# A change to a kernel

A Trainium2 kernel in Tile. Each change is traced through the code before it is run; then its result is given, and at the end why.

## The inputs

From the reference program:

~~~python
D_MODEL = 1024
BATCH = 1
SEQ = 2048
DEPTH = 1
HEAD_DIM = 64
N_HEADS = D_MODEL // HEAD_DIM
N_SB_HEADS = N_HEADS // 2
N_CA_HEADS = N_HEADS - N_SB_HEADS
D_SB = N_SB_HEADS * HEAD_DIM
D_CA = N_CA_HEADS * HEAD_DIM
D_IN = 3 * D_SB + 3 * D_CA
D_FF = 4 * D_MODEL
CHUNK = 64
LEFT_CHUNKS = 8
BAND = (LEFT_CHUNKS + 1) * CHUNK
REL_CLIP = 128
N_REL = 2 * REL_CLIP + 1
Q_BLOCK = 128
EPS = 1e-6
NEG_INF = -1e30
kernel_name = "hybrid_stickbreak_chunkrel_adaln_encoder"
_drawn_inputs = setup_inputs
def setup_inputs(seed: int = 0) -> dict:
    key = jax.random.key(seed)
    ks = jax.random.split(key, 16)
    f32 = jnp.float32
    x = jax.random.normal(ks[0], (BATCH, SEQ, D_MODEL), f32)
    c = jax.random.normal(ks[1], (BATCH, D_MODEL), f32)
    g_norm1 = 1.0 + 0.01 * jax.random.normal(ks[2], (DEPTH, D_MODEL), f32)
    w_in = jax.random.normal(ks[3], (DEPTH, D_MODEL, D_IN), f32) * D_MODEL ** -0.5
    g_q = 1.0 + 0.01 * jax.random.normal(ks[4], (DEPTH, HEAD_DIM), f32)
    g_k = 1.0 + 0.01 * jax.random.normal(ks[5], (DEPTH, HEAD_DIM), f32)
    rel_bias = 0.1 * jax.random.normal(ks[6], (DEPTH, N_CA_HEADS, N_REL), f32)
    w_o = jax.random.normal(ks[7], (DEPTH, D_MODEL, D_MODEL), f32) * D_MODEL ** -0.5
    g_norm2 = 1.0 + 0.01 * jax.random.normal(ks[8], (DEPTH, D_MODEL), f32)
    w1 = jax.random.normal(ks[9], (DEPTH, D_MODEL, D_FF), f32) * D_MODEL ** -0.5
    w2 = jax.random.normal(ks[10], (DEPTH, D_FF, D_MODEL), f32) * D_FF ** -0.5
    w_ada = jax.random.normal(ks[11], (DEPTH, D_MODEL, 6 * D_MODEL), f32) * (0.5 * D_MODEL ** -0.5)
    b_ada = 0.01 * jax.random.normal(ks[12], (DEPTH, 6 * D_MODEL), f32)
    return {"x": x, "c": c, "g_norm1": g_norm1, "w_in": w_in, "g_q": g_q, "g_k": g_k,
            "rel_bias": rel_bias, "w_o": w_o, "g_norm2": g_norm2, "w1": w1, "w2": w2,
            "w_ada": w_ada, "b_ada": b_ada}
def setup_inputs(seed=0):
    import zlib
    import numpy as np
    out = dict(_drawn_inputs(seed))
    spreads = {}
    factors = {'g_norm1': 8.0, 'g_q': 8.0, 'g_k': 8.0, 'rel_bias': 8.0, 'g_norm2': 8.0, 'b_ada': 3.443}
    for name, (base, spread) in spreads.items():
        noise = np.random.default_rng([zlib.crc32(name.encode()), seed]).standard_normal(out[name].shape)
        drawn = base * np.exp(spread * noise) if base else spread * noise
        out[name] = __import__('jax').numpy.asarray(drawn.astype(out[name].dtype))
    for name, factor in factors.items():
        out[name] = (out[name] * factor).astype(out[name].dtype)
    return out
~~~

## The kernel

This version passes the check below. Parts that the changes do not touch are left out, as marked.

~~~python
from contextlib import ExitStack
from itertools import product
import concourse.bass as bass
import concourse.tile as tile
from concourse import mybir
from concourse.masks import make_identity
from concourse._compat import with_exitstack
F32 = mybir.dt.float32
F32R = mybir.dt.float32r
BF16 = mybir.dt.bfloat16
AF = mybir.ActivationFunctionType
ALU = mybir.AluOpType
# ... lines 13 to 15 left out
P = 128
S = 2048
D = 1024
HD = 64
NH = 8
DFF = 4096
KT = D // P
TB = 512
NTB = S // TB
CW = 256
# ... lines 26 to 33 left out
class Banks:
    def __init__(self, *homes):
        self.homes = list(homes)
    def tile(self, shape, dtype, tag, name):
        pl, tag, bufs = self.homes.pop(0)
        self.homes.append((pl, tag, bufs))
        return pl.tile(shape, dtype, tag=tag, name=name, bufs=bufs)
class Later:
    def __init__(self):
        self.jobs = []
    def add(self, ticks, job):
        self.jobs.append([ticks, job])
# ... lines 46 to 56 left out
def encoder_kernel(ctx, tc, xT, c, g1, g2, w_in, w_rest, gqk, bias, w_o, w1, w2, w_ada, b_ada, out):
    nc = tc.nc
    act, dve, pool, sp = nc.scalar, nc.vector, nc.gpsimd, nc.sync
    pe = Ordered(tc, nc.tensor)
    osp = Ordered(tc, nc.sync)
    WIN = 640
    cpool = ctx.enter_context(tc.tile_pool(name="cpool", bufs=1))
    dram = ctx.enter_context(tc.tile_pool(name="dram", bufs=1, space=DRAM))
    rp = ctx.enter_context(tc.tile_pool(name="rp", bufs=2))
    rows = {}
    ring = ctx.enter_context(tc.tile_pool(name="ring", bufs=3))
    padr = ctx.enter_context(tc.tile_pool(name="padr", bufs=1, side="right"))
    padr.tile([P, 56], F32, tag="pad", name="padr")
    pz = ctx.enter_context(tc.tile_pool(name="pz", bufs=4, space=PSUM))
    zb, db = (pz, "z", 4), (pz, "ps", 2)
    dense = Banks(db)
    hx = ctx.enter_context(ExitStack())
    hxp = hx.enter_context(tc.tile_pool(name="hxp", bufs=KT))
    def scratch(name, shape, *counts):
        return {i: dram.tile(shape, F32, name=name + "_".join(map(str, i))) for i in product(*map(range, counts))}
    scr_q = scratch("scr_q", [P, 2, TB], 2, NTB, NH // 2)
    scr_k = scratch("scr_k", [2, P, TB], 2, NTB, NH // 2)
    scr_v = scratch("scr_v", [NH // 2, P, TB // P, 2 * HD], 2, NTB, 2)
    scr_m = scratch("scr_m", [P, 2, TB], NTB, KT)
    scr_x = scratch("scr_x", [P, TB], NTB, KT)
    scr_w = scratch("scr_w", [P, KT, 2, CW], 12)
    scr_wo = scratch("scr_wo", [P, 2, KT, P], KT)
    scr_b = scratch("scr_b", [P, WIN], NH)
# ... lines 85 to 91 left out
    mhalf = cpool.tile([P, 2 * NH], F32, name="mhalf")
# ... lines 93 to 102 left out
    def column(tag):
        small[tag].append(small[tag].pop(0))
# ... lines 105 to 116 left out
    def norm_sums(pl, src, tg, eng=None):
        acc = pl.tile([P, TB], F32, tag="nsa", name=f"nsa{tg}")
        for k in range(KT):
            x = src(k)
            if k == 0:
                act.activation(acc, x, AF.Square)
                continue
            sq = pl.tile([P, TB], F32, tag="nsq", name=f"nsq{tg}_{k}")
            act.activation(sq, x, AF.Square)
            (eng or dve).tensor_tensor(acc, acc, sq, op=ALU.add)
        return acc
    def norm_sum(pp, acc, tg):
        pv = pp.tile([P, TB], F32, tag="ps", name=f"pv{tg}")
        for i in range(4):
            pe.matmul(pv[:, i : i + 1], acc[:, i * P : (i + 1) * P], ones[:, 0:1], start=True, stop=True)
# ... lines 132 to 136 left out
    def norm_rstd(pl, pp, acc, tg, meanwhile=None):
        v = norm_mean(pl, norm_sum(pp, acc, tg), tg)
# ... lines 139 to 155 left out
    def norm_apply(which, x, k, dst, pl, tg):
# ... lines 157 to 159 left out
        act.activation(x, x, AF.Identity, scale=a, bias=b)
# ... lines 161 to 165 left out
    def store_qk(kind, ca, ps, st, pair, tb, g=None):
# ... lines 167 to 171 left out
        at = (ca, tb, pair)
        sp.dma_start(scr_k[at].rearrange("l d t -> d l t") if kind else scr_q[at], st.bitcast(F32))
    def store_v(ca, ps, pl, hf, tb, t2, nm):
        sv = pl.tile([P, 4, 2, 2, HD], F32R, tag="st", name=f"sv{nm}")
        split(sv[:, :, :, 0, :], sv[:, :, :, 1, :], ps.rearrange("p (t h d) -> p h t d", t=2, d=HD))
        sp.dma_start(
            scr_v[ca, tb, hf][:, :, 2 * t2 : 2 * t2 + 2, :].rearrange("h p t e -> p h (t e)"),
# ... lines 179 to 181 left out
    def residual(g, n, ps, xr):
        dve.scalar_tensor_tensor(xr, ps, mod[:, 2 * KT + n : 2 * KT + n + 1], xr, op0=ALU.mult, op1=ALU.add)
        stores.append(lambda: sp.dma_start(scr_x[g, n], xr))
    def load_residual(g, n, pl):
        xr = temp(f"xr{g}_{n}") if drain else pl.tile([P, TB], F32, tag="xr", name=f"xr{g}_{n}")
        sp.dma_start(xr, xT[n * P : (n + 1) * P, g * TB : (g + 1) * TB])
# ... lines 188 to 190 left out
    pa, er = ctx.enter_context(ExitStack()), ctx.enter_context(ExitStack())
    if True:
        xp = er.enter_context(tc.tile_pool(name="xp", bufs=KT + 2, side="right"))
        adaw = er.enter_context(tc.tile_pool(name="adaw", bufs=4, side="right"))
        hp = er.enter_context(tc.tile_pool(name="hp", bufs=1, side="right"))
        np_ = pa.enter_context(tc.tile_pool(name="np_", bufs=2))
        padn = pa.enter_context(tc.tile_pool(name="padn", bufs=1))
        padn.tile([P, 32], F32, tag="pad", name="padn")
        stp = pa.enter_context(tc.tile_pool(name="stp", bufs=6))
        wp = pa.enter_context(tc.tile_pool(name="wp", bufs=WT))
        ppc = er.enter_context(tc.tile_pool(name="ppC", bufs=1, space=PSUM))
# ... lines 202 to 209 left out
        def ada(j):
            wa = adaw.tile([P, D], F32, tag="wa", name=f"wa{j}")
            sp.dma_start(wa, w_ada[j * P : (j + 1) * P, :])
# ... lines 213 to 217 left out
        def load_raw(key, m, q=None):
            p = key[1]
            if p < 4:
                raws[key, 0] = ring.tile([P, KT, CW], F32, tag="r8", name=f"wr{key[0]}_{p}")
                src = w_in[p]
            else:
                raws[key, m] = ring.tile([P, KT // 2, TB], F32, tag="r8", name=f"wr{key[0]}_{p}_{m}")
                src = w_rest[p // 2 - 2][:, m * KT // 2 : (m + 1) * KT // 2, :]
            (q or sp).dma_start(raws[key, m], src)
# ... lines 227 to 231 left out
        def weight_parts(key, m):
            f, p = key
            w = w_tile(f"{f}_{p}_{m}")
            wts.setdefault(key, []).append(w)
# ... lines 236 to 244 left out
            if f == 0 and p in VALS:
                for c in range(2):
                    behind.add(
                        2 + m // 4,
                        lambda c=c: sp.dma_start(
# ... lines 250 to 268 left out
        def project(key, tb, ht, last):
# ... lines 270 to 288 left out
            kind, ca = piece // 2 % 3, piece // 6
            qh = []
            for tt in range(4):
# ... lines 292 to 301 left out
                if kind == 2:
                    if tt % 2 == 0:
                        svs = [
                            stp.tile([P, NH // 2, 2, 2, HD], F32R, tag="st", name=f"sv{nm}_{tt}_{hf}") for hf in range(2)
                        ]
                    for hf, sv in enumerate(svs):
                        half = ps[:, hf * CW : (hf + 1) * CW].rearrange("p (h d) -> p h d", d=HD)
                        split(sv[:, :, tt % 2, 0, :], sv[:, :, tt % 2, 1, :], half)
                        if tt % 2:
                            sp.dma_start(
                                scr_v[ca, tb, hf][:, :, tt - 1 : tt + 1, :].rearrange("h p t e -> p h (t e)"),
# ... lines 313 to 316 left out
                sq = np_.tile([P, TB], F32, tag="nsq", name=f"csq{nm}_{tt}")
                act.activation(sq, ps, AF.Square)
                v = np_.tile([P, NH], F32, tag="cv", name=f"cv{nm}_{tt}")
                dve.tensor_reduce(v, sq.rearrange("p (h d) -> p h d", d=HD), axis=AX.X, op=ALU.add)
                dve.tensor_scalar(v, v, 1.0 / HD, EPS, op0=ALU.mult, op1=ALU.add)
                y = np_.tile([P, NH], F32, tag="cy", name=f"cy{nm}_{tt}")
                t = np_.tile([P, NH], F32, tag="ct", name=f"ct{nm}_{tt}")
                rsqrt(y, v, t)
                def scale(tt=tt, ps=ps, y=y):
                    q = stp.tile([P, TB], F32, tag="qh", name=f"qh{nm}_{tt}", bufs=6)
                    qh.append(q)
                    dve.tensor_tensor(
                        q.rearrange("p (h d) -> p h d", d=HD), ps.rearrange("p (h d) -> p h d", d=HD),
                        y.unsqueeze(2).to_broadcast([P, NH, HD]), op=ALU.mult,
                    )
                scales.append([0, scale])
# ... lines 333 to 341 left out
        def prepare_wo(n):
            raw = stp.tile([P, KT, P], F32, tag="bg", name=f"wo{n}", bufs=2)
            sp.dma_start(raw, w_o[n])
            def rest():
                hi, lo = (stp.tile([P, KT, P], F32R, tag="st", name=f"wo{x}{n}") for x in "hl")
                split(hi, lo, raw)
                for l, w in enumerate((hi, lo)):
                    sp.dma_start(scr_wo[n,][:, l, :, :], w.bitcast(F32))
            behind.add(4, rest)
        def prepare_bias(h):
            b = stp.tile([P, WIN], F32, tag="bg", name=f"b{h}", bufs=2)
            sp.dma_start(b, bias[h])
            def rest():
                pool.memset(b[0:HD, WIN - HD :], NEG)
                pool.memset(b[HD:P, 0:HD], NEG)
                sp.dma_start(scr_b[h,], b)
            behind.add(4, rest)
        xts, hts = {}, {}
# ... lines 360 to 368 left out
        def load_x(tb, q=None):
            xts[tb] = []
            for k in range(KT):
                xt = xp.tile([P, TB], F32, tag="xt", name=f"xt{tb}_{k}")
                (q or sp).dma_start(xt, xT[k * P : (k + 1) * P, tb * TB : (tb + 1) * TB])
                xts[tb].append(xt)
        def start_norm(tb, wait, more):
            tg = f"a{tb}"
            acc = norm_sums(np_, lambda k: xts[tb][k], tg)
            def second():
                dg = norm_rstd(np_, pq, acc, tg)
# ... lines 380 to 385 left out
        def end_norm(tb, ht=None, half=None):
            if ht is not None:
                hts[tb] = ht
            ht = hts[tb]
            for k, x in enumerate(xts[tb]):
# ... lines 391 to 393 left out
                act.activation(ht[k][:, 0, :], x, AF.Identity, bias=b)
# ... lines 395 to 411 left out
        def load_first(k):
            if k % 2 == 0:
                wraw.append(ring.tile([P, 2, 3, CW], F32, tag="r8", name=f"wf{k}"))
# ... lines 415 to 421 left out
        def first_scale(k):
            g = gcol[:, 0, k : k + 1]
            act.activation(aff[:, 0, k : k + 1], mod[:, KT + k : KT + k + 1], AF.Identity, scale=g, bias=g)
# ... lines 425 to 439 left out
        acc = norm_sums(np_, lambda k: xts[3][k], "a3")
        hts[3] = h_tile(3)
        wide = hp.tile([P, KT, 2, 2, CW], F32R, tag="hp", name="wide")
        w2s = [four(w_tile(f"first_{m}")) for m in range(4)]
        pss = [b.tile([P, TB], F32, tag="ps", name=f"pq{p}_3_{n}") for b, (p, n) in zip((pp, pp, pq) * 2, product(first, range(2)))]
        def first_w(k):
            wr = wraw[k // 2][:, k % 2]
            split(w2s[k // 2][:, k % 2, 0], w2s[k // 2][:, k % 2, 1], wr[:, 2, :], pool)
            split(wide[:, k, 0, :, :], wide[:, k, 1, :, :], wr[:, 0:2, :], pool)
# ... lines 449 to 454 left out
        def first_parts(k):
            x, b, (hi, lo) = xts[3][k], mod[:, k : k + 1], (hts[3][k][:, l, :] for l in range(2))
            act.activation(hi, x, AF.Identity, bias=b)
            dve.scalar_tensor_tensor(lo, x, b, hi.bitcast(F32), op0=ALU.add, op1=ALU.subtract)
        v = norm_mean(np_, norm_sum(pq, acc, "a3"), "a3")
# ... lines 460 to 486 left out
        for k in range(KT):
# ... lines 488 to 491 left out
            if k > 1:
                norm_apply(0, xts[3][k], k, hts[3], np_, "a3")
# ... lines 494 to 509 left out
            for m, p in enumerate(first):
                hi, lo = [w2s[k // 2][:, k % 2, l] if p == 2 else wide[:, k, l, p] for l in range(2)]
                for n in range(2):
                    cl = slice(n * P, (n + 1) * P)
                    mm3(
                        pss[2 * m + n], hi[:, cl], lo[:, cl], hts[3][k][:, 0, :], hts[3][k][:, 1, :],
# ... lines 516 to 518 left out
        sp = osp
# ... lines 520 to 525 left out
        for i in range(NH):
# ... lines 527 to 530 left out
        def hook(job, n):
            if (job, n) == ((0, 3, 3), 1):
                dve.tensor_scalar_mul(gqk_s[:, 0:1], gqk_sb[:, 0:1], 0.125)
                dve.tensor_copy(gqk_s[:, 1:2], gqk_sb[:, 1:2])
                for p in range(2):
                    sp.dma_start(scr_w[p,], wide[:, :, :, p, :].bitcast(F32))
# ... lines 537 to 555 left out
            if (job, n) == ((1, 6, 0), 1):
                sp.dma_start(scr_h, whole[0].bitcast(F32))
        def run_job(n):
            nonlocal credit
# ... lines 560 to 565 left out
            bank = project(key, t, hts[t], last)
# ... lines 567 to 570 left out
                norms.tick()
                later.tick()
                credit += (2.4 if key[0] else 1.65) if key[1] > 3 else 1.0 * key[0]
                while todo and credit > 0:
                    cost, job = todo.pop(0)
                    job()
                    credit -= cost
            for _ in bank:
                pass
            assert not coming
        for n in range(len(jobs) - 1):
            run_job(n)
        for _, job in todo:
            job()
        todo.clear()
        behind.flush()
        affine(1)
    er.close()
    ph = ctx.enter_context(ExitStack())
    if True:
        kp0 = ph.enter_context(tc.tile_pool(name="kp0", bufs=3, side="right"))
        zp = ph.enter_context(tc.tile_pool(name="zp", bufs=5, side="right"))
        zw = ph.enter_context(tc.tile_pool(name="zw", bufs=12, side="right"))
        ppo = ctx.enter_context(tc.tile_pool(name="ppo", bufs=2, space=PSUM))
        ab = (ppo, "acc", 2)
        held = kp0.tile([P, TB], F32, tag="held", name="held", bufs=1)
        pool.memset(held, 0.0)
        pool.affine_select(
            out=held[:, :P], in_=held[:, :P], pattern=[[1, P]], base=0, channel_multiplier=-1,
            compare_op=ALU.is_gt, fill=1.0,
        )
        ldq = osp
        sp = nc.sync
        def load_q(ca, h, g):
            q = kp0.tile([P, 2, TB], F32R, tag="q", name=f"q{ca}_{h}_{g}")
            r = (h % 2) * HD
# ... lines 607 to 635 stand in the diff
            if u.h % 2:
                soon.append(lambda: total(u, o, tmp))
        def total(u, o, tmp):
            pool.tensor_tensor(o, o, tmp, op=ALU.add)
            soon.append(lambda: soon.append(lambda: keep(u, o)))
        def keep(u, o):
            os = op.tile([P, 2, TB], F32R, tag="os", name=f"os{u.nm}", bufs=1)
            split(os[:, 0, :], os[:, 1, :], o, pool)
            q = act if u is units[-1] else sp
            q.dma_start(scr_m[u.g, u.ca * 4 + u.h // 2], os.bitcast(F32))
            pairs[u.g] += 1
            if pairs[u.g] == KT and u.g > 0:
                filler.append(Filler(outproj, u.g))
        pend = {}
        pairs = [0] * NTB
        class Unit:
            def __init__(self, h, g, first, last):
                self.h, self.g, self.first, self.last = h, g, first, last
                self.nm = f"{self.ca}_{h}_{g}"
                self.ws = []
                self.wt = {}
            def transposes(self, j):
                nm = f"{self.nm}_{j}"
                wt = pz.tile([P, TB], F32, tag="z", name=f"wt{nm}")
                for kb, q0, q1, at in self.banks[j]:
                    for n, qi in enumerate(range(q0, q1), at):
                        pe.transpose(wt[:, n * P : (n + 1) * P], self.weights(qi, kb), ident)
                self.wt[j] = wt
            def parts(self, j):
                nm = f"{self.nm}_{j}"
                wt = self.wt[j]
                wh = wtp.tile([P, TB], F32R, tag="wth", name=f"wth{nm}")
                wl = wtp.tile([P, TB], F32R, tag="wtl", name=f"wtl{nm}")
                n = P * sum(q1 - q0 for _, q0, q1, _ in self.banks[j])
                split(wh[:, :n], wl[:, :n], wt[:, :n])
                self.wt[j] = wh, wl
            def values(self, j):
                if j == 0 and self.first:
                    pend["acc"] = ppo.tile([P, TB], F32, tag="acc", name=f"acc{self.nm}")
                self.acc = pend["acc"]
                w = self.wt.pop(j)
                end = self.last and j == len(self.banks) - 1
                for m, (kb, q0, q1, at) in enumerate(self.banks[j]):
# ... lines 679 to 685 stand in the diff
                    soon.append(lambda: finish(self))
        DIAG = [[(3, 0, 4, 0)], [(2, 0, 3, 0), (0, 0, 1, 3)], [(1, 0, 2, 0)]]
        class SB(Unit):
            ca = 0
            def __init__(self, h, g, c):
                self.c = c
                super().__init__(h, g, c == g, c == NTB - 1)
                self.nm += f"_{c}"
                self.diag = c == g
                self.weight = 0.7 if self.diag else 1.0
                if self.diag:
                    self.banks = DIAG
                else:
                    self.banks = [[(kb, 0, 4, 0)] for kb in (3, 2, 1, 0)]
            def load(self):
                if self.first:
                    pend["q"] = load_q(0, self.h, self.g)
                    pend["last"] = [None] * 4
# ... lines 704 to 717 stand in the diff
                n = TB - c0
                self.z = z = pz.tile([P, TB], F32, tag="z", name=f"z{nm}")
                qs = slice(qi * P, (qi + 1) * P)
                pe.matmul(z[:, :n], self.q[:, 0, qs], self.k[:, c0:], start=True, stop=False)
                pe.matmul(z[:, :n], self.q[:, 1, qs], self.k[:, c0:], start=False, stop=True)
            def soft1(self, qi):
                nm = f"{self.nm}_{qi}"
                c0 = qi * P if self.diag else 0
                n = TB - c0
                z = self.z
                b = zw.tile([P, TB], F32, tag="w", name=f"b{nm}")
                pt = zp.tile([P, TB + 1], F32, tag="p", name=f"p{nm}")
                act.activation(z[:, :n], z[:, :n], AF.Sigmoid, scale=-0.125)
                before = ones[:, 0:1] if self.diag else self.carry[qi]
                pool.tensor_copy(pt[:, 0:1], before)
                if self.diag:
                    dve.tensor_tensor_scan(pt[:, 1 : n + 1], z[:, :n], held[:, :n], 1.0, op0=ALU.mult, op1=ALU.max)
                else:
                    dve.tensor_tensor_scan(
                        pt[:, 1 : n + 1], z[:, :n], zero.to_broadcast([P, n]), before, op0=ALU.mult, op1=ALU.add
                    )
                pool.tensor_tensor(b[:, :n], pt[:, :n], pt[:, 1 : n + 1], op=ALU.subtract)
                self.carry[qi] = pt[:, n : n + 1]
                self.ws.append((b, c0))
            def soft2(self, qi):
                pass
            def weights(self, qi, kb):
                w, c0 = self.ws[qi]
                return w[:, kb * P - c0 : (kb + 1) * P - c0]
        class CA(Unit):
            ca = 1
            def __init__(self, h, g):
                super().__init__(h, g, True, True)
                self.weight = 0.9 * (1 if g < NTB - 1 else 0.55)
                self.nk = min(2 * TB, S - g * TB)
                if self.nk == TB:
                    self.banks = DIAG
                else:
# ... lines 756 to 775 stand in the diff
            def scores(self, qi):
                nm = f"{self.nm}_{qi}"
                n, hn = self.size(qi)
                if qi == 0 and n > hn:
                    self.tails = pz.tile([P, TB], F32, tag="z", name=f"ct{nm}")
                    for i in range(STEPS):
                        t = self.tails[:, i * P : (i + 1) * P]
                        ks = slice(i * P + TB, i * P + WIN)
                        for l in range(2):
                            pe.matmul(t, self.q[:, l, i * P : (i + 1) * P], self.k[:, ks], start=l == 0, stop=l == 1)
                self.z = z = pz.tile([P, TB], F32, tag="z", name=f"cz{nm}")
                ks = slice(qi * P, qi * P + hn)
                for l in range(2):
                    pe.matmul(z[:, :hn], self.q[:, l, qi * P : (qi + 1) * P], self.k[:, ks], start=l == 0, stop=l == 1)
            def tail(self, qi):
                nm = f"{self.nm}_{qi}"
                n, hn = self.size(qi)
                s = zp.tile([P, WIN], F32, tag="p", name=f"s{nm}")
                m = 3e38
                if n > hn:
                    m = column("m0")
                    t = self.tails[:, qi * P : (qi + 1) * P]
                    dve.tensor_tensor_reduce(s[:, hn:n], t, self.bt[:, hn:n], -1.0, 3e38, ALU.add, ALU.min, m)
                self.sm[qi] = (s, m)
            def soft1(self, qi):
                nm = f"{self.nm}_{qi}"
                n, hn = self.size(qi)
                if qi == 0:
                    self.sm = {}
                    self.tail(0)
                self.s, m = self.sm.pop(qi)
                self.m = column("m1")
                dve.tensor_tensor_reduce(
                    self.s[:, :hn], self.z[:, :hn], self.bt[:, :hn], -1.0, m, ALU.add, ALU.min, self.m
                )
                if qi < STEPS - 1:
                    self.tail(qi + 1)
            def soft2(self, qi):
                nm = f"{self.nm}_{qi}"
                n = min(WIN, self.nk - qi * P)
                e = zw.tile([P, WIN], F32, tag="w", name=f"e{nm}")
                l = column("l")
                r = column("r")
                act.activation(e[:, :n], self.s[:, :n], AF.Exp, bias=self.m, scale=-1.0, accum_out=l)
                self.ws.append(e)
# ... lines 821 to 823 left out
                first.append(scale)
            def weights(self, qi, kb):
                return self.ws[qi][:, (kb - qi) * P : (kb - qi + 1) * P]
# ... lines 827 to 829 left out
        class Filler:
            def __init__(self, make, *x):
                self.tiles, self.firsts, self.got = [], [], []
                self.gen = make(self, *x)
                self.src = next(self.gen)
            def weight(self):
                if self.firsts:
                    self.got.append(self.firsts.pop(0)())
            def weights(self):
                while self.firsts:
                    self.weight()
                return self.got
            def fetch(self, n):
                while len(self.tiles) < n:
                    pl = (hx2, hxp, hxp)[turn[0] % 3]
                    turn[0] += 1
                    for k in range(len(self.tiles), len(self.tiles) + KT // 2):
                        t = pl.tile([P, 2, TB], F32R, tag="hx", name=f"fx{turn[0]}_{k}")
                        sp.dma_start(t.bitcast(F32), self.src(k))
                        self.tiles.append(t)
            def ahead(self):
                if self.src:
                    self.fetch(KT // 2)
            def moving(self):
                if self.src:
                    self.fetch(KT)
                return self.tiles
        def fill_qkv(self, tb, ht, pieces):
            def load(piece, i):
                w = ring.tile([P, KT // 2, 2, CW], F32R, tag="r8", name=f"fw{tb}_{piece}_{i}")
                sp.dma_start(w.bitcast(F32), scr_w[piece,][:, i * 4 : i * 4 + 4, :, :])
# ... lines 861 to 867 left out
            for n, piece in enumerate(pieces):
                grp, hf = divmod(piece, 2)
                w, nxt = nxt, []
                for j in range(2):
# ... lines 872 to 876 left out
                    for tt in range(last + 1):
                        tl = slice((2 * j + tt) * P, (2 * j + tt + 1) * P)
                        for k in range(KT):
                            if j and tt == last and k in (0, 4):
                                if n + 1 < len(pieces):
                                    nxt.append(load(pieces[n + 1], k // 4))
# ... lines 883 to 893 left out
                    def keep(grp=grp, hf=hf, j=j, ps=ps, nm=nm, piece=piece):
# ... lines 895 to 898 left out
                        else:
                            st = fp.tile([P, 4, 2, 2, HD], F32R, tag="st", name=f"sv{nm}")
                            src, hi, lo = ps.rearrange("p (t h d) -> p h t d", t=2, d=HD), st[:, :, :, 0, :], st[:, :, :, 1, :]
                            home = scr_v[grp // 3, tb, hf][:, :, 2 * j : 2 * j + 2, :].rearrange("h p t e -> p h (t e)")
                        act.copy(hi, src)
                        st2 = st if grp < 2 else st.rearrange("p h t l d -> p h (t l d)")
                        def rest(lo=lo, src=src, hi=hi, home=home, st2=st2, got=(piece, tb) if j else None):
                            dve.tensor_tensor(lo, src, hi.bitcast(F32), op=ALU.subtract)
                            sp.dma_start(home, st2.bitcast(F32))
                            if got:
                                have.add(got)
                        second.append(rest)
                    yield keep
        def outproj(self, g):
            def load(n):
                w = ring.tile([P, 2, KT, P], F32R, tag="r8", name=f"ow{g}_{n}")
                sp.dma_start(w.bitcast(F32), scr_wo[n,])
                return w
            self.firsts = [lambda n=n: load(n) for n in range(2)]
            yield lambda k: scr_m[g, k]
            mx = self.moving()
            ws = self.weights()
            rx = load_residual(g, 0, xrp)
            yield "wait"
            for n in range(KT):
                w, xr = ws.pop(0), rx
                if g == 1:
                    resident[n] = w
                if n + 2 < KT:
                    ws.append(load(n + 2))
                elif g > 1:
                    yield "weight"
                if n + 1 < KT:
                    rx = load_residual(g, n + 1, xrp)
                else:
                    yield "ahead"
                ps = dense.tile([P, TB], F32, tag="ps", name=f"po{g}_{n}")
                for k in range(KT):
                    for i, (l, m) in enumerate(((0, 0), (0, 1), (1, 0))):
                        pe.matmul(
                            ps, w[:, l, k, :], mx[k][:, m, :], start=k == 0 and i == 0, stop=k == KT - 1 and i == 2
                        )
                        yield 1.0
                yield lambda n=n, ps=ps, xr=xr: finish_row(g, n, ps, xr)
        def finish_row(g, n, ps, xr):
            residual(g, n, ps, xr)
            if g < 2 and drain:
                return
            stores.pop()()
# ... lines 948 to 954 stand in the diff
            def add(sq):
                pool.tensor_tensor(rows[g], rows[g], sq, op=ALU.add)
                if n == KT - 1:
                    later.add(3, second)
            def second():
                pv = norm_sum(dense, rows[g], f"m{g}")
                def mean():
                    v = norm_mean(op, pv, f"m{g}")
                    y = op.tile([P, 4], F32, tag="ny", name=f"nym{g}")
                    rsqrt(y, v, op.tile([P, 4], F32, tag="nt", name=f"ntm{g}"))
                    later.add(3, lambda: spread(y))
                later.add(2, mean)
            def spread(y):
                dg = norm_diag(op, y, f"m{g}")
                later.add(2, lambda: third(dg))
            def third(dg):
                pr = dense.tile([P, TB], F32, tag="ps", name=f"prm{g}")
                for i in range(4):
                    pe.matmul(pr[:, i * P : (i + 1) * P], ones, dg[:, i, :], start=True, stop=True)
                later.add(1, lambda: dve.tensor_copy(rows[g], pr))
            if n == 0:
                rows[g] = rp.tile([P, TB], F32, tag="r", name=f"r{g}")
            soon.append(square)
        LAG = 8
        STEPS = 4
        AVLAG = 3
        CAP = 5
# ... lines 982 to 993 stand in the diff
        rest = 0
        late, soon, first, second = [], [], [], []
        def fill(part, more=0):
            nonlocal credit, rest, work, weight
            credit = min(credit, CAP) + part * (work - credit) / (weight * 0.95) + more
            weight -= part
            rest = max(0, rest - 1)
            while credit >= 1 and filler and not rest:
                got = next(filler[0].gen, None)
                if got is None:
                    filler.pop(0)
                elif got == "ahead":
                    for f in filler[1:2]:
                        f.ahead()
                elif got == "weight":
                    for f in filler[1:2]:
                        f.weight()
                elif callable(got):
                    soon.append(got)
                    rest = 1
                elif got in RESTS:
                    rest = RESTS[got]
                else:
                    credit -= got
                    work -= got
        def force(f):
            got = next(f.gen, None)
            if callable(got):
# ... lines 1022 to 1027 stand in the diff
                    later.flush()
                    for job in soon:
                        job()
                    soon.clear()
                    while second:
                        second.pop(0)()
                    force(filler[0])
# ... lines 1035 to 1041 stand in the diff
        run_job(len(jobs) - 1)
        units[0].scores(0)
        later.flush()
# ... lines 1045 to 1051 stand in the diff
        fp = ph.enter_context(tc.tile_pool(name="fp", bufs=3))
        wtp = ph.enter_context(tc.tile_pool(name="wtp", bufs=4))
        ldq = sp
        steps = [(u, st) for u in units for st in range(STEPS)]
        for i in range(len(steps) + LAG):
# ... lines 1057 to 1065 stand in the diff
            soon.clear()
            js = []
            if back is not None:
                nb = len(back.banks)
                js = range(nb * bs // STEPS, nb * (bs + 1) // STEPS)
            for j in js:
                back.transposes(j)
            turned = front is not None and i and front.ca != steps[i - 1][0].ca
            if front is not None and not turned:
                front.soft1(fs)
            while first:
                first.pop(0)()
            while second:
                second.pop(0)()
            for j in js:
                back.parts(j)
                late.append((back, j))
            if turned:
                front.soft1(fs)
            if front is not None:
                front.soft2(fs)
            for job in done:
                if turned:
                    later.add(3, job)
                else:
                    job()
            while len(late) > AVLAG:
                value(*late.pop(0))
            if i + 1 < len(steps):
                u, st = steps[i + 1]
                u.scores(st)
            fill(front.weight if front else 0.6, 6 if turned else 0)
            later.tick()
        for u, j in late:
            value(u, j)
        while soon:
# ... lines 1102 to 1105 left out
    sp = osp
    drain.append(True)
    ph.close()
# ... lines 1109 to 1113 left out
    pm = ctx.enter_context(ExitStack())
    if True:
        opp = pm.enter_context(tc.tile_pool(name="opp", bufs=8, side="right"))
        tp = pm.enter_context(tc.tile_pool(name="tp", bufs=7, side="right"))
        spare = pm.enter_context(tc.tile_pool(name="spare", bufs=1, side="right"))
        accp = pm.enter_context(tc.tile_pool(name="accp", bufs=12, side="right"))
        hop = {k: pm.enter_context(tc.tile_pool(name=f"hop{k}", bufs=1, side="right")) for k in range(2)}
        np2 = pm.enter_context(tc.tile_pool(name="np2", bufs=2, side="right"))
        pp = Banks(zb, zb, ab, db, zb, zb, ab, db)
        def operand(src, nm, eng=None, dst=None):
# ... lines 1124 to 1127 left out
        def raw_pair(shape, dtype, name):
            homes.append(homes.pop(0))
            return homes[-1].tile(shape, dtype, tag="r8", name=name)
# ... lines 1131 to 1140 left out
        def at(n, job):
            jobs.setdefault(n, []).append(job)
        hops = {}
        def norm2(tb, step):
            acc = rp.tile([P, TB], F32, tag="r", name=f"r{tb}")
            xs = {}
            def load(k):
                xs[k] = temp(f"xn{tb}_{k}")
                sp.dma_start(xs[k], scr_x[tb, k])
            def add(k):
                x = xs.pop(k)
                act.activation(x if k else acc, x, AF.Square)
                if k:
                    dve.tensor_tensor(acc, acc, x, op=ALU.add)
            def second():
                dg = norm_rstd(np2, pp, acc, f"m{tb}")
                def third():
# ... lines 1158 to 1160 left out
                    dve.tensor_copy(acc, pr)
                    rows[tb] = acc
                later.add(2, third)
            for k in range(KT):
                at(step + k, lambda k=k: load(k))
                at(step + k + 4, lambda k=k: add(k))
            at(step + KT + 4, lambda: later.add(2, second))
        def right_blocks(mb, k, home):
            y = {}
            tiles = [(nm, 2 * mb + tb, k + HK * kk) for nm, tb, kk in (("11", 1, 0), ("12", 0, 0), ("21", 1, 1), ("22", 0, 1))]
            def load():
                for nm, tb, kk in tiles:
                    y[nm] = home(f"y{mb}_{k}_{nm}")
                    sp.dma_start(y[nm], scr_x[tb, kk])
# ... lines 1175 to 1181 left out
            def scale():
                for nm, tb, kk in tiles:
                    dve.tensor_tensor(y[nm], y[nm], rows[tb], op=ALU.mult)
                    act.activation(
                        y[nm], y[nm], AF.Identity, scale=aff[:, 1, kk : kk + 1], bias=mod[:, 3 * KT + kk : 3 * KT + kk + 1]
# ... lines 1187 to 1214 left out
        class First(Step):
# ... lines 1216 to 1226 left out
            def load(self):
                d, j = First.pair.setdefault((self.mb, self.j), {}), self.j
                if not d:
                    t = raw_pair([P, 2, KT, P], F32, f"w1_{self.mb}_{j}")
                    for s in range(2):
                        d[s] = t[:, s]
                        sp.dma_start(d[s], w1[2 * j + s])
# ... lines 1234 to 1296 left out
            def keep(self, i, src):
                sp.dma_start(scr_hid[self.mb, i, self.j // 2][:, self.j % 2, :], src)
        def second_sums(j, step):
            t = []
            def load():
                t.append(raw_pair([P, 2, 2, TB], F32, f"w2s_{j}"))
                for s in range(2):
                    sp.dma_start(t[0][:, s].rearrange("p r n -> p (r n)"), w2[2 * j + s])
            def out(i, dst, a, b, op):
                tile = {nm: t[0][:, s, r, :] for nm, s, r in (("11", 0, 0), ("21", 0, 1), ("12", 1, 0), ("22", 1, 1))}
                column_sum(dve, tile[dst], tile[a], tile[b], op)
                sp.dma_start(scr_s[i - 1 if i < 7 else 0, j // 2][:, j % 2, :], tile[dst])
            at(step - (6 if j else 0), load)
            sums = ((5, "22", "21", "22", ALU.add), (7, "21", "11", "21", ALU.subtract))
            sums += ((6, "11", "22", "11", ALU.subtract), (3, "12", "12", "11", ALU.subtract))
            for n, x in enumerate(sums):
                at(step + n + (0 if j else 4), lambda x=x: out(*x))
        class Second(Step):
# ... lines 1315 to 1318 left out
            def load(self):
# ... lines 1320 to 1322 left out
                sp.dma_start(h, scr_hid[mb, i, j // 2])
                if i in (1, 2, 4):
                    r, s = {1: (0, 0), 2: (0, 1), 4: (1, 1)}[i]
                    for q in range(2):
                        sp.dma_start(w[:, q, :], w2[2 * (j + q) + s][:, r * TB : (r + 1) * TB])
                else:
                    sp.dma_start(w, scr_s[i - 1 if i < 7 else 0, j // 2])
# ... lines 1330 to 1353 left out
            def load_base(self):
                i, d = self.i, Second.whole
                for n in range(HK):
                    d["x", n] = temp(f"x{self.nm}_{n}")
                    sp.dma_start(d["x", n], scr_x[2 * self.mb + (i in (2, 4)), n + HK * (i in (7, 4))])
# ... lines 1359 to 1363 left out
            def out(self, n, ps):
# ... lines 1365 to 1381 left out
                sp.dma_start(out[nn * P : (nn + 1) * P, tb * TB : (tb + 1) * TB], x)
        class Mixed(Step):
            parts = {}
            def __init__(self, g, n, at):
                self.g, self.n = g, n
                self.tiles = 0 if at else KT
                self.frees = KT if at == KT - 1 else 0
            def fetch(self, *ks):
                for k in range(*ks):
                    m = Mixed.parts[k] = opp.tile([P, 2, TB], F32R, tag="op", name=f"opm{self.g}_{k}")
                    sp.dma_start(m.bitcast(F32), scr_m[self.g, k])
            def load(self):
                g, n = self.g, self.n
                self.w = resident.pop(n, None)
                if self.w is None:
                    self.w = ring.tile([P, 2, KT, P], F32R, tag="r8", name=f"wo{g}_{n}")
                    sp.dma_start(self.w.bitcast(F32), scr_wo[n,])
            def load_row(self):
                g, n = self.g, self.n
                self.xr = kept(f"xr{g}_{n}")
                sp.dma_start(self.xr, xT[n * P : (n + 1) * P, g * TB : (g + 1) * TB])
# ... lines 1403 to 1418 left out
        for mb in (1, 0):
            begin = len(steps)
            steps += [First(mb, j, i) for j in range(NP) for i in PRODUCTS]
            for j in range(NP):
# ... lines 1423 to 1425 left out
                if j > mb:
                    at(begin + max(7 * j - 13, 2 if mb else -6), f.load)
                    at(begin + 7 * j - 9, f.fetch)
            if not mb:
                at(begin - 8, steps[begin].load)
            if mb:
# ... lines 1432 to 1434 left out
                for k in range(HK):
                    begins = end + 16 + 10 * k
                    for n, job in zip((0, 5, 7, 9), right_blocks(0, k, temp)):
                        at(begins + n, job)
            steps += [Second(mb, i, j) for i in PRODUCTS for j in range(NP)]
            for n in range(begin + 7 * NP, len(steps), 2):
                at(n - (12 if n == begin + 7 * NP else 7), steps[n].load)
# ... lines 1442 to 1445 left out
        left = filler.pop(0)
# ... lines 1447 to 1467 left out
        hx.close()
        hop.update({k: pm.enter_context(tc.tile_pool(name=f"hop{k}", bufs=1)) for k in (2, 3)})
# ... lines 1470 to 1474 left out
        for n, now in enumerate(pieces):
            for k, m in now:
                at(n, lambda k=k, m=m: some(k, m))
# ... lines 1478 to 1489 left out
                firsts = spare.tile([P, 2, 2, TB], F32R, tag="r8", name="opr")
# ... lines 1491 to 1497 left out
def _lay_out(i):
# ... lines 1499 to 1501 left out
    return {
# ... lines 1503 to 1509 left out
        "bias": i["rel_bias"][0][:, rel],
# ... lines 1511 to 1532 left out
~~~

## The check

Each version is built for the chip and then run in the instruction-level simulator with its race detector on. The run must end, and the outputs must be finite and agree with the reference within bounds. A version can fail by a data race, a semaphore race, a deadlock, NaN or inf, wrong values, a read of memory that it has not written, or a refusal by the build. The simulator fills memory that was never written with NaN and refuses most reads of bytes that still belong to an earlier tile. Tile gives a tile its slot at its first write; tiles of one tag take their slots in the order in which the code first writes them, while other ready work may be reordered; a deadlock over slots is found when the kernel is built. The race detector takes semaphore waits and drains, with what follows from them, as order. Queue order serves between TensorE's matmuls and transposes, except in the row-tile case below; on another engine it does not order a compute instruction's write after an earlier compute instruction's read, whatever the distance. It also counts as data races, when nothing orders them, two engines on one PSUM bank and 32-partition quadrant, reads included; two matmuls from different row tiles of one tiling mode into one bank and quadrant; and two Pool instructions in which different Q7 cores both read or both write the same 16 partitions, the cores being counted from each operand's start partition. A wait on an engine's compute instruction covers its earlier compute instructions. Most reads of SBUF or PSUM bytes last written under another tensor's name are refused, padding included.

## Change 1, to the kernel above

~~~diff
--- before.py
+++ after.py
@@ -607,29 +607,23 @@
             for dup in range(2):
                 ldq.dma_start(q[dup * HD : (dup + 1) * HD, :, :].bitcast(F32), scr_q[ca, g, h // 2][r : r + HD])
             return q
-        def load_k(ca, h, tb, n, nm):
-            k = (kp1 if ca else kp0).tile([P, n * TB], F32R, tag=f"k{ca}", name=f"k{ca}_{h}_{nm}")
+        def load_k(ca, h, tb, n, k, at=0):
             r = (h % 2) * HD
             for i in range(n):
                 for l in range(2):
                     ldq.dma_start(
-                        k[l * HD : (l + 1) * HD, i * TB : (i + 1) * TB].bitcast(F32),
+                        k[l * HD : (l + 1) * HD, (at + i) * TB : (at + i + 1) * TB].bitcast(F32),
                         scr_k[ca, tb + i, h // 2][l, r : r + HD],
                     )
-            return k
-        def load_v(ca, h, tb, n, nm):
-            v = (kp1 if ca else kp0).tile([P, n * TB // P, 2 * HD], F32R, tag=f"v{ca}", name=f"v{ca}_{h}_{nm}", bufs=3 if ca == 0 else 2)
-            for i in range(n):
-                ldq.dma_start(
-                    v[:, i * 4 : i * 4 + 4].bitcast(F32),
-                    scr_v[ca, tb + i, h // 4][h % 4],
-                )
+        def load_v(ca, h, tb, nm):
+            v = vp.tile([P, TB // P, 2 * HD], F32R, tag="v", name=f"v{ca}_{h}_{nm}_{tb}")
+            ldq.dma_start(v.bitcast(F32), scr_v[ca, tb, h // 4][h % 4])
             return v
         def finish(u):
             r = (u.h % 2) * HD
             q = HD - r
             if u.h % 2 == 0:
-                pend["o", u.g] = [op.tile([P, TB], F32, tag=t, name=f"{t}{u.nm}") for t in ("o", "otmp")]
+                pend["o", u.g] = [op.tile([P, TB], F32, tag=t, name=f"{t}{u.nm}", bufs=3) for t in ("o", "otmp")]
             o, tmp = pend["o", u.g]
             act.copy(tmp[r : r + HD, :], u.acc[q : q + HD, :])
             act.copy(o[r : r + HD, :], u.acc[r : r + HD, :])
@@ -679,7 +673,7 @@
                     mine = slice(at * P, (at + q1 - q0) * P)
                     for l in range(2):
                         pe.matmul(
-                            self.acc[:, q0 * P : q1 * P], self.v[:, kb, :], w[l][:, mine],
+                            self.acc[:, q0 * P : q1 * P], self.v[kb // 4][:, kb % 4, :], w[l][:, mine],
                             start=self.first and j + m + l == 0, stop=end and l == 1 and m == len(self.banks[j]) - 1,
                         )
                 if end:
@@ -704,14 +698,15 @@
                 self.q = pend["q"]
                 self.carry = pend["last"]
                 if pend.get("k0") != (self.h, self.c):
-                    pend["k"] = load_k(0, self.h, self.c, 1, f"{self.g}_{self.c}")
+                    pend["k"] = kp0.tile([P, TB], F32R, tag="k0", name=f"k0{self.nm}")
+                    load_k(0, self.h, self.c, 1, pend["k"])
                     pend["k0"] = self.h, self.c
                 self.k = pend["k"]
             def load_values(self):
                 if pend.get("v0") != (self.h, self.c):
-                    pend["v"] = load_v(0, self.h, self.c, 1, f"{self.g}_{self.c}")
+                    pend["v"] = load_v(0, self.h, self.c, f"{self.g}")
                     pend["v0"] = self.h, self.c
-                self.v = pend["v"]
+                self.v = [pend["v"]]
             def scores(self, qi):
                 nm = f"{self.nm}_{qi}"
                 c0 = qi * P if self.diag else 0
@@ -756,20 +751,26 @@
                     self.banks = [[(3, 0, 4, 0)], [(4, 0, 4, 0)]]
                     self.banks += [[(kb, 0, kb + 1, 0), (kb + 5, kb + 1, 4, kb + 1)] for kb in (2, 1, 0)]
             def load(self):
-                h, g, nk = self.h, self.g, self.nk
+                h, g = self.h, self.g
                 self.q = load_q(1, h, g)
-                if g == NTB - 1:
-                    self.k, self.bt = pend["wide"].k[:, TB:], pend["wide"].bt
-                    return
-                pend["wide"] = self
-                self.k = load_k(1, h, g, nk // TB, f"{g}")
-                self.bt = op.tile([P, WIN], F32, tag="bias", name=f"bias{h}_{g}", bufs=2)
-                sp.dma_start(self.bt, scr_b[h,])
+                if g < 2:
+                    n = 3 if g else 2
+                    k = kp1.tile([P, n * TB], F32R, tag="k1", name=f"k1{self.nm}", bufs=2 if g else 3)
+                    bt = op.tile([P, WIN], F32, tag="bias", name=f"bias{self.nm}", bufs=2)
+                    pend["wide"] = k, bt
+                    load_k(1, h, g, 2, k)
+                    sp.dma_start(bt, scr_b[h,])
+                k, self.bt = pend["wide"]
+                if g == 2:
+                    load_k(1, h, NTB - 1, 1, k, 2)
+                self.k = k[:, max(g - 1, 0) * TB :]
             def load_values(self):
-                if self.g == NTB - 1:
-                    self.v = pend["values"][:, 4:]
-                    return
-                pend["values"] = self.v = load_v(1, self.h, self.g, self.nk // TB, f"{self.g}")
+                h, g = self.h, self.g
+                if g < 2:
+                    pend["values"] = [load_v(1, h, g + i, f"{g}") for i in range(2)]
+                if g == 2:
+                    pend["values"].append(load_v(1, h, NTB - 1, f"{g}"))
+                self.v = pend["values"] if g < 2 else pend["values"][g - 1 :]
             def size(self, qi):
                 n = min(WIN, self.nk - qi * P)
                 return n, min(n, TB)
@@ -948,7 +949,7 @@
             if g < 2:
                 return
             def square():
-                sq = rows[g] if n == 0 else op.tile([P, TB], F32, tag="otmp", name=f"sq{g}_{n}")
+                sq = rows[g] if n == 0 else op.tile([P, TB], F32, tag="otmp", name=f"sq{g}_{n}", bufs=3)
                 act.activation(sq, xr, AF.Square)
                 if n:
                     soon.append(lambda: add(sq))
@@ -982,12 +983,11 @@
         units = []
         for h in range(NH):
             units += [SB(h, 2, 2), SB(h, 2, 3), SB(h, 3, 3)]
-        units += [CA(h, g) for h in range(NH) for g in (2, 3)]
-        units += [CA(h, 1) for h in range(NH)]
+        units += [CA(h, g) for h in range(NH) for g in (1, 2, 3)]
         units += [SB(h, g, c) for g in (1, 0) for h in range(NH) for c in range(g, NTB)]
         units += [CA(h, 0) for h in range(NH)]
         have = set()
-        filler = [Filler(fill_qkv, 1, hts[1], (2, 3, 0, 1, 10, 11)), Filler(fill_qkv, 0, None, (2, 3, 0, 1, 4, 5, 10, 11))]
+        filler = [Filler(fill_qkv, 1, hts[1], (10, 11, 2, 3, 0, 1)), Filler(fill_qkv, 0, None, (2, 3, 0, 1, 4, 5, 10, 11))]
         work = 14 * 48.0 + 5 * KT * KT * 3 / 2
         weight = STEPS * sum(u.weight for u in units) + LAG * 0.6
         credit = 0.0
@@ -1022,6 +1022,10 @@
                 got()
             return None if got is None else callable(got)
         def load(u):
+            nonlocal kp1
+            if u.ca and u.g == 0 and u.h == 0:
+                narrow.close()
+                kp1 = narrow.enter_context(tc.tile_pool(name="kp2", bufs=3, side="right"))
             need = (10, 11) if u.ca else (2, 3, 0, 1) + ((4, 5) if u.g == 0 else ())
             if u.g < 2:
                 while not all((p, u.g) in have for p in need):
@@ -1035,7 +1039,7 @@
             u.load()
         def value(u, j):
             u.values(j)
-        VST = 2, 5
+        VST = 2
         AHEAD = 2
         for u in units[:AHEAD]:
             load(u)
@@ -1045,7 +1049,9 @@
         pa.close()
         hx2 = hx.enter_context(tc.tile_pool(name="hx2", bufs=KT // 2))
         xrp = hx.enter_context(tc.tile_pool(name="xrp", bufs=3))
-        kp1 = ph.enter_context(tc.tile_pool(name="kp1", bufs=3, side="right"))
+        vp = ph.enter_context(tc.tile_pool(name="vp", bufs=6, side="right"))
+        narrow = ph.enter_context(ExitStack())
+        kp1 = narrow.enter_context(tc.tile_pool(name="kp1", bufs=2, side="right"))
         op = ph.enter_context(tc.tile_pool(name="op", bufs=2))
         pado = ph.enter_context(tc.tile_pool(name="pado", bufs=1))
         pado.tile([P, 80], F32, tag="pad", name="pado")
@@ -1057,9 +1063,9 @@
             if i % STEPS == 0:
                 if i // STEPS + AHEAD < len(units):
                     load(units[i // STEPS + AHEAD])
-            for vi in (i - VST[0], i - VST[1]):
-                if vi >= 0 and vi % STEPS == 0 and vi // STEPS < len(units) and VST[units[vi // STEPS].ca] == i - vi:
-                    units[vi // STEPS].load_values()
+            vi = i - VST
+            if vi >= 0 and vi % STEPS == 0 and vi // STEPS < len(units):
+                units[vi // STEPS].load_values()
             front, fs = steps[i] if i < len(steps) else (None, 0)
             back, bs = steps[i - LAG] if i >= LAG else (None, 0)
             done = list(soon)
~~~

### Trace

Step 1. Hunks, in order.
- `load_k` fills a tile passed to it, at chunk `at`. `load_v` makes one [P, 4, 128] F32R tile (2048 B per partition) from the new pool `vp`, tag "v".
- `finish`: tags "o" and "otmp" in `op` take `bufs=3`.
- `values` reads `self.v[kb // 4][:, kb % 4, :]`.
- `SB.load` makes its own "k0" tile; `SB.load_values` wraps a one-entry list.
- `CA.load` makes a k tile at g 0 or 1 (2 or 3 chunks) and shares it through `pend["wide"]`, adding chunk 3 at g = 2. `CA.load_values` does likewise with a list of V tiles.
- `square`: "otmp" with `bufs=3`.
- Units: CA runs g = 1, 2, 3 per head. Filler 1 produces pieces 10, 11 first.
- `load` swaps pool `kp1` for `kp2` at CA(0,0). `VST` becomes 2 for all units. Pools `vp` and `kp1`, and the ExitStack `narrow`, are set up after `pa.close()`.

Step 2. Are the K indices right? CA(h,1): n = 3, tile [P, 1536]; `load_k(1, h, 1, 2, k)` puts tb 1 and 2 in columns 0–511 and 512–1023. CA(h,2): `load_k(1, h, 3, 1, k, 2)` puts tb 3 in 1024–1535. Views: g=1 starts at 0, g=2 at 512, g=3 at 1024. `nk` is 1024, 1024, 512. The widest tail read is `i * P + WIN` = 384 + 640 = 1024, so g=1 reads 0–1023 (written), and g=2 reads 512–1535 (1024–1535 written at its own load). At g=3, hn = 512 - 128·qi, so reads end at 1535. CA(h,0): [P, 1024] holds tb 0 and 1 and its view starts at 0. Every column read has a writer under the same tile.

Step 3. V lists. g=1 makes [tb1, tb2]; g=2 appends tb3 and takes `[1:]` = [tb2, tb3]; g=3 takes `[2:]` = [tb3]. g=1 keeps the list itself, but its banks use kb 0–7, entries 0 and 1 only. g=3 uses DIAG, kb ≤ 3, entry 0. g=0 makes [tb0, tb1]. In SB, kb ≤ 3. `load_values` runs in unit order, so `pend["values"]` is always the same head's. Tile names hold ca, h, g, tb and are distinct.

Step 4. Are the DRAM bytes there in time? CA(0,1) is unit 24 and is loaded at step 88. `need = (10, 11)` with g=1 < 2, so the loop forces filler 1 until (10,1) and (11,1) are in `have`, which `rest` adds after the store is issued. Filler 1 now begins with those two, so the force is short. SB(0,1,1) still needs (2,3,0,1) at tb 1 and is unit 48, as before. scr_v of CA for tb 2 and 3 comes from the earlier projections, as the old g=2 units required. The weight store for pieces 10 and 11 goes through `behind`, flushed before this phase; the exact initial load in `fill_qkv` is left out.

Step 5. "k1" slots in kp1 (2). Head h's tile, with first unit u, is written at step 4(u-2) and last read by scores of u+2, issued at step 4u+10. The next head takes the other slot at 4(u+1). Head h+2 writes at 4(u+4) = 4u+16, after the last read. The bias tile, `bufs=2`, has the same span; `soft1` of u+2 ends at step 4u+11. Both fit.

Step 6. "v" slots (6). In the triples, loads fall at 4u+2 (two) and 4u+6 (one), and the next triple starts at 4u+14. The triple after that starts at 4u+26, beyond the last read of tb3 near 4u+22. In the CA g=0 run each unit takes two, so unit u+3 wants unit u's slots at step 4u+14.

Step 7. Can that case lock? A g=0 unit has 5 banks; its last goes into `late` at step 4u+11. Steps 4u+12, 13 and 14 each add one bank, so `len(late) > AVLAG` pops it at 4u+14, after `load_values` at the top of that step. The load thus precedes the slot's last reader in code order. `ldq = sp` with `sp = nc.sync`, not `Ordered`, so that DMA can be held back while other ready work goes. The freeing matmuls are on the ordered PE chain, and nothing ahead of them there reads the V of unit u+3. The result is a delay and no cycle.

Step 8. "o" and "otmp". With g interleaved, `pend["o", 1]`, `["o", 2]` and `["o", 3]` are all open from an even head to the next: three of each, against three slots. The pair for heads 2/3, g=1, is first written twelve steps after the finish of head 1, g=1; `keep` follows a finish by about three steps. Is "otmp" starved by `sq`? Those come from outproj(2) and (3), appended only when `pairs[g] == KT`, after CA(7,2) and CA(7,3). By then at most the g=3 pair is still open, then one SB pair at a time, leaving slots for `sq`.

Step 9. Filler supply. Outproj(2) becomes available near unit 48 of 112, about 43% of the weight, roughly 500 of 1152 work units. The two `fill_qkv` fillers hold 14 · 48 = 672. The queue does not run dry first, so the "ahead" and "weight" hand-over still finds a next filler.

Step 10. The pool swap. On the right side the order is padr, kp0, zp, zw, vp, kp1; `op`, `pado`, `fp` and `wtp` have no `side="right"`. `narrow.close()` therefore removes the top of the right stack. kp1 holds 2 · 6144 = 12288 B; kp2 holds 3 · 4096 = 12288 B, the same. An ExitStack can be entered again after close, and `ph.close()` closes it before vp. `nonlocal kp1` binds the name assigned in `encoder_kernel`, and `CA.load` reads it after the swap. The last kp1 reader, CA(7,3), is 56 units earlier. In kp2 unit u+3 writes at 4(u+1), after unit u's last scores at 4u+2; three slots suffice.

Step 11. Space. Removed: v0 3 · 2048 = 6144 and v1 2 · 4096 = 8192. Added: vp 12288 and "o"/"otmp" 2 · 2048 = 4096. k1 stays at 12288. Net growth is 16384 - 14336 = 2048 B per partition. The kernel is tightly packed: the visible pools reach about 223000 B, against 229376 B physical. `cpool` and the tile of `norm_diag` are left out, so the total cannot be closed. This stays the main open point. Before `pa.close()`, kp0 is 6144 B smaller.

Step 12. PSUM and engines. No new PSUM tile or engine operation appears. The "acc", "z" and "ps" tags keep their counts, and wide units following wide units already occurred in the old g=1 run. The V operand [P, 128] F32R keeps its shape, and `start`/`stop` flags are untouched. The three SB/CA turns remain.

Step 13. Weighing. No index, lifetime or order fault was found. The riskiest new access is the g=2 view `k[:, 512:]` of a tile begun by g=1, closed by `load_k(1, h, NTB - 1, 1, k, 2)`. The most likely failure would be a refusal for 2 KiB of space, then a slot cycle on "otmp" or "v". The forecast is that it passes.

Verdict before the run: it passes the check (chance of passing: 80 in 100).

### Result

The version passed the check. It also gave the right result on a Trainium2 chip.

## Why change 1 passed

A near version deadlocked:

~~~text
DeadlockException: Deadlock detected!
Tile otmp1_0_3_7009 (needed by I-7010, InstTensorCopy from kernel.py::33) is waiting for a slot of tag 'otmp' of pool 'op' (bufs=2); all of that tag's slots are held by otmp1_0_1_6771, otmp1_0_2_6924.
Tile q1_3_1_7161 (needed by I-7162, InstDMACopy from kernel.py::608) is waiting for a slot of tag 'q' of pool 'kp0' (bufs=3); all of that tag's slots are held by q1_2_1_6794, q1_2_2_6900, q1_2_3_7030.
Tile cz1_2_1_2_7081 (needed by I-7082, InstMatmult from kernel.py::33) is waiting for a slot of tag 'z' of pool 'pz' (bufs=4); all of that tag's slots are held by ct1_2_1_0_7017, cz1_2_1_1_7055, wt1_1_2_0_7033, wt1_1_2_1_7061.
[cut]
~~~

From that version to this one:

~~~diff
--- before.py
+++ after.py
@@ -617,5 +617,5 @@
                     )
         def load_v(ca, h, tb, nm):
-            v = (kp1 if ca else kp0).tile([P, TB // P, 2 * HD], F32R, tag=f"v{ca}", name=f"v{ca}_{h}_{nm}_{tb}", bufs=5 if ca else 3)
+            v = vp.tile([P, TB // P, 2 * HD], F32R, tag="v", name=f"v{ca}_{h}_{nm}_{tb}")
             ldq.dma_start(v.bitcast(F32), scr_v[ca, tb, h // 4][h % 4])
             return v
@@ -624,5 +624,5 @@
             q = HD - r
             if u.h % 2 == 0:
-                pend["o", u.g] = [op.tile([P, TB], F32, tag=t, name=f"{t}{u.nm}") for t in ("o", "otmp")]
+                pend["o", u.g] = [op.tile([P, TB], F32, tag=t, name=f"{t}{u.nm}", bufs=3) for t in ("o", "otmp")]
             o, tmp = pend["o", u.g]
             act.copy(tmp[r : r + HD, :], u.acc[q : q + HD, :])
@@ -950,5 +950,5 @@
                 return
             def square():
-                sq = rows[g] if n == 0 else op.tile([P, TB], F32, tag="otmp", name=f"sq{g}_{n}")
+                sq = rows[g] if n == 0 else op.tile([P, TB], F32, tag="otmp", name=f"sq{g}_{n}", bufs=3)
                 act.activation(sq, xr, AF.Square)
                 if n:
@@ -1050,4 +1050,5 @@
         hx2 = hx.enter_context(tc.tile_pool(name="hx2", bufs=KT // 2))
         xrp = hx.enter_context(tc.tile_pool(name="xrp", bufs=3))
+        vp = ph.enter_context(tc.tile_pool(name="vp", bufs=6, side="right"))
         narrow = ph.enter_context(ExitStack())
         kp1 = narrow.enter_context(tc.tile_pool(name="kp1", bufs=2, side="right"))
~~~

The weak point is the new unit order, `for g in (1, 2, 3)` inside each head. `finish` opens a `pend["o", u.g]` pair at an even head. `total` and `keep` give it back only after the odd head's `finish`. Three pairs are therefore open at once, one per g. `bufs=3` on "o" and "otmp" in `finish`, repeated for the `sq` tiles in `square`, holds exactly three.

The near version has the same order with the pool's two slots. Its message shows the lock directly: `otmp1_0_3_7009`, needed by I-7010, waits while `otmp1_0_1_6771` and `otmp1_0_2_6924` hold both slots. These can go only after head 1's copies into them and `total`.

I-7010 is reported at the same line, `kernel.py::33`, as the matmul I-7082, which waits to write `cz1_2_1_2_7081`. So the ScalarE copies likely pass through the `Ordered` wrapper, and head 1's copies stand behind I-7010. The rebinding line is not printed. The waits on 'q' and 'z' are likely backed-up work.

The deciding rule is the message's and Tile's: a slot is reused only once its holder is released. Before the change, `for g in (2, 3)` with g = 1 in a run of its own kept at most two pairs open.

The trace in hindsight. Step 8 decided it: three open pairs against three slots, and `sq` tiles arriving only after CA(7,2). The near run confirms that count.

Step 9, "about 43% of the weight", is false: 48 of 112 is the unit count. The first 48 units carry 150.24 of 388.64, about 39%; the supply conclusion survives, since the two fillers hold 672.

Step 10, "56 units earlier", is false: CA(0,0) is unit 104 and CA(7,3) unit 47, so 57.

Step 13 called the g = 2 K view the riskiest new access and put a refusal for space ahead of a slot cycle on "otmp" or "v"; the near version failed by the slot cycle on "otmp". The pass settles the open space total of step 11 and the "v" slots of step 7. Step 4 leaned in part on the left-out start of `fill_qkv`.

To carry over. When units are reordered so that tiles opened by one head close only at the next, count how many groups are open together and compare that with the tag's `bufs`, including every other user of the tag.
